# A change to a kernel

A Trainium2 kernel in Tile for eight cores. Each change is traced through the code before it is run; then its result is given, and at the end why.

## The inputs

From the reference program:

~~~python
D_MODEL = 1024
BATCH = 1
SEQ = 256
DEPTH = 2
N_MIXERS = 2
N_HEADS = 16
HEAD_DIM = D_MODEL // N_HEADS
D_ATTN = N_HEADS * HEAD_DIM
DILATED_GROUPS = ((128, 1), (512, 4), (2048, 16))
N_GROUPS = len(DILATED_GROUPS)
BLOCK = 128
D_FF = 7 * D_MODEL // 2
N_EXPERTS = 8
TOP_K = 2
RMS_EPS = 1e-6
kernel_name = 'hybrid_dilated_stickbreaking_moe'
_drawn_inputs = setup_float32
def setup_float32(seed: int = 0) -> dict:
    key = jax.random.key(0)
    ks = jax.random.split(key, 14)
    n_a = (DEPTH + 1) // 2
    n_b = DEPTH // 2
    def w(k, shape, fan_in):
        return jax.random.normal(k, shape, jnp.float32) * (fan_in ** -0.5)
    return {
        'x': jax.random.normal(ks[0], (BATCH, SEQ, D_MODEL), jnp.float32),
        'mix_norm': 1.0 + 0.02 * jax.random.normal(ks[1], (DEPTH, D_MODEL), jnp.float32),
        'ffn_norm': 1.0 + 0.02 * jax.random.normal(ks[2], (DEPTH, D_MODEL), jnp.float32),
        'dil_w_in': w(ks[3], (n_a, D_MODEL, N_GROUPS * 3 * D_ATTN), D_MODEL),
        'dil_w_out': w(ks[4], (n_a, D_ATTN, D_MODEL), D_ATTN),
        'sb_w_qkv': w(ks[5], (n_b, D_MODEL, 3 * D_ATTN), D_MODEL),
        'sb_w_out': w(ks[6], (n_b, D_ATTN, D_MODEL), D_ATTN),
        'ffn_w_gate_up': w(ks[7], (n_a, D_MODEL, 2 * D_FF), D_MODEL),
        'ffn_w_down': w(ks[8], (n_a, D_FF, D_MODEL), D_FF),
        'moe_w_router': w(ks[9], (n_b, D_MODEL, N_EXPERTS), D_MODEL),
        'moe_w_gate_up': w(ks[10], (n_b, N_EXPERTS, D_MODEL, 2 * D_FF), D_MODEL),
        'moe_w_down': w(ks[11], (n_b, N_EXPERTS, D_FF, D_MODEL), D_FF),
        'final_norm': 1.0 + 0.02 * jax.random.normal(ks[12], (D_MODEL,), jnp.float32),
    }
def setup_float32(seed=0):
    import zlib
    import numpy as np
    out = dict(_drawn_inputs(seed))
    spreads = {}
    factors = {}
    for name, (base, spread) in spreads.items():
        noise = np.random.default_rng([zlib.crc32(name.encode()), seed]).standard_normal(out[name].shape)
        drawn = base * np.exp(spread * noise) if base else spread * noise
        out[name] = __import__('jax').numpy.asarray(drawn.astype(out[name].dtype))
    for name, factor in factors.items():
        out[name] = (out[name] * factor).astype(out[name].dtype)
    return out
def setup_inputs():
    return {k: jnp.asarray(v).astype(jnp.bfloat16) for k, v in setup_float32(0).items()}
~~~

## The kernel

This version passes the check below. Lines that stand in the diff are not repeated here, as marked.

~~~python
import numpy as np
import ml_dtypes
from concourse import mybir
# ... lines 4 to 9 stand in the diff
ALL = [list(range(8))]
NEG = -1e30
EPS = 1e-6
def input_shard_spec():
    m = ("core_a", "core_b", "hbm")
    return {
        "moe_w_gate_up": (None, m, None, None),
        "moe_w_down": (None, m, None, None),
        "dil_w_out": (None, m, None),
        "sb_w_out": (None, m, None),
        "ffn_w_down": (None, m, None),
    }
def _consts():
    bf = ml_dtypes.bfloat16
    i = np.arange(128)
    ident = np.eye(128, dtype=np.float32)
    maskT = np.where(i[:, None] < i[None, :], 0.0, NEG).astype(np.float32)
    ntri = np.where(i[:, None] >= i[None, :], -1.0, 0.0).astype(np.float32)
    none_ = -np.ones((128, 128), np.float32)
    mean = np.full((128, 128), 1.0 / 1024, np.float32)
    ones = np.ones((128, 128), np.float32)
    sut = np.where(i[:, None] < i[None, :], 1.0, 0.0).astype(np.float32)
    cst = np.stack([ident, maskT, ntri, none_, mean, ones, sut], 1).astype(bf)
    sl = 2.0 ** (-8.0 * np.arange(1, 17) / 16)
    mb = np.zeros((8, 128, 2, 2, 3, 128), np.float32)
    for o in range(2):
        rel = o * 128 + i[:, None] - i[None, :]
        for g, dil in enumerate((1, 4, 16)):
            ok = (rel >= 0) & (rel % dil == 0)
            if g == 0:
                ok &= rel <= 128
            for hd in range(16):
                mb[hd // 2, :, hd % 2, o, g] = np.where(ok, -sl[hd] * rel, NEG)
    mb = mb.reshape(8 * 128, 2 * 2 * 384).astype(bf)
    onehot = np.zeros((8, 128, 8), np.float32)
    for e in range(8):
        onehot[e, :, e] = 1
    onehot = onehot.reshape(1024, 8)
    iota = np.broadcast_to(np.arange(256, dtype=np.float32), (128, 256)).copy()
    return cst, mb, onehot, iota
def kernel(tc, ins, outs):
# ... lines 51 to 56 stand in the diff
    oh_d = nc.inline_tensor(oh_np)
    iota_d = nc.inline_tensor(iota_np)
# ... lines 59 to 177 stand in the diff
            V.tensor_scalar(out=xn[:, b, :], in0=xt[:, b, :], scalar1=rs0[:, b:b + 1], scalar2=None, op0=OP.mult)
        with tc.psum_pool(name="pt", bufs=1) as PT:
            gps = PT.tile([128, 128], BF, name="gps")
            T.transpose(gps[:], graw[:], ident)
            V.tensor_copy(gT[:], gps[:, 0:40].rearrange("p (a f) -> p a f", a=5))
            for f in range(8):
                tp = PT.tile([128, 256], BF, name="tp", tag="tp", bufs=4)
                for b in range(2):
                    T.transpose(tp[:, b * 128:(b + 1) * 128], xn[:, b, f * 128:(f + 1) * 128], ident)
                if f % 2 == 0:
# ... lines 188 to 217 stand in the diff
                        else:
                            evac(g, kT[:, g, :], ps[:, 0:256])
                sc = []
                for h in range(2):
                    qh = (qA, qB)[h]
                    s_ = PA.tile([128, 3, 512], F32, name="sc", tag="sc", bufs=2)
                    for bank, (o, qb, kb) in enumerate(((0, 0, 0), (1, 1, 0), (0, 1, 1))):
                        T.matmul(s_[:, bank, 0:384], ident, mb[:, h, o, :], start=True, stop=False)
                        for g in range(3):
                            T.matmul(s_[:, bank, g * 128:(g + 1) * 128], qh[:, g, qb * 128:(qb + 1) * 128],
                                     kT[:, g, kb * 128:(kb + 1) * 128], start=False, stop=(g == 2))
# ... lines 229 to 295 stand in the diff
                    else:
                        V.tensor_copy(kS[:], ps[:, 0:256])
                zts, lts = [], []
                for rep in range(2):
                    for h in range(2):
                        qh = (qA, qB)[h][:, 0, :]
                        zt = PB.tile([128, 512], F32, name="zt", tag="zt", bufs=4)
                        T.matmul(zt[:, 0:256], kS[:, 0:128], qh, start=True, stop=False)
                        T.matmul(zt[:, 256:384], kS[:, 128:256], qh[:, 128:256], start=False, stop=False)
# ... lines 305 to 344 stand in the diff
                    T.matmul(ms[0:32, 0:1], sq[:, f, :], mean[:, 0:1], start=(f == 0), stop=(f == 7))
                lg = PB.tile([128, 512], F32, name="lg", tag="mm")
                for f in range(8):
                    T.matmul(lg[0:32, 0:8], hg[:, f, :], wr[:, f, :], start=(f == 0), stop=(f == 7))
                rstd = P.tile([32, 1], F32, name="rstdr")
                rms_rstd(rstd[:], ms[0:32, 0:1])
                for j in range(2):
                    tp = PB.tile([32, 512], BF, name="xtp", tag="mm")
                    for i in range(4):
                        T.transpose(tp[:, i * 128:(i + 1) * 128], hg16[:, j * 4 + i, :], ident)
                    V.tensor_scalar(out=xtok[:, j * 512:(j + 1) * 512], in0=tp[:], scalar1=rstd[:], scalar2=None, op0=OP.mult)
                all_gather(6, xall[:], xtok[:], "R (b t) f -> S (R t) b f", {"b": 2, "t": 16})
                lgs = P.tile([32, 8], F32, name="lgs")
                V.tensor_scalar(out=lgs[:], in0=lg[0:32, 0:8], scalar1=rstd[:], scalar2=None, op0=OP.mult)
                top = P.tile([32, 8], F32, name="top")
                V.max(out=top[:], in_=lgs[:])
                tw = P.tile([32, 2], F32, name="tw")
# ... lines 362 to 368 stand in the diff
                V.reciprocal(tr[:], te1[:])
                V.tensor_tensor(out=tw[:, 1:2], in0=te[:], in1=tr[:], op=OP.mult)
                V.tensor_tensor(out=tw[:, 0:1], in0=tr[:], in1=tw[:, 1:2], op=OP.subtract)
                g2 = P.tile([32, 8], F32, name="g2")
                V.tensor_scalar(out=g2[:], in0=lgs[:], scalar1=top[:, 1:2], scalar2=tw[:, 1:2], op0=OP.is_ge, op1=OP.mult)
# ... lines 374 to 379 stand in the diff
                ge = P.tile([128, 2], F32, name="ge")
                V.tensor_reduce(out=ge[:], in_=ge8[:], axis=AX.X, op=OP.add)
# ... lines 382 to 442 stand in the diff
                    T.matmul(ms[0:32, 0:1], sqf[:, f, :], mean[:, 0:1], start=(f == 0), stop=(f == 7))
                rstf = P.tile([32, 1], F32, name="rstf")
                rms_rstd(rstf[:], ms[0:32, 0:1])
                for j in range(2):
                    tp = PB.tile([32, 512], BF, name="ftp", tag="mm")
                    for i in range(4):
                        T.transpose(tp[:, i * 128:(i + 1) * 128], hgf[:, j * 4 + i, :], ident)
                    V.tensor_scalar(out=yfin[:, j * 512:(j + 1) * 512], in0=tp[:], scalar1=rstf[:], scalar2=None, op0=OP.mult)
                all_gather(8, yall[:], yfin[:], "R (b t) f -> S (R t) b f", {"b": 2, "t": 16})
        ov = out[0, :, :].rearrange("(r b t) f -> b r t f", r=8, b=2)
        for b in range(2):
            nc.sync.dma_start(out=ov[b], in_=yall[:, b, :])
~~~

## The check

Each version is built for the chip and then run in the instruction-level simulator with its race detector on. The run must end, and the outputs must be finite and agree with the reference within bounds. A version can fail by a data race, a semaphore race, a deadlock, NaN or inf, wrong values, a read of memory that it has not written, or a refusal by the build. The simulator fills memory that was never written with NaN and refuses most reads of bytes that still belong to an earlier tile. Tile gives a tile its slot at its first write; tiles of one tag take their slots in the order in which the code first writes them, while other ready work may be reordered; a deadlock over slots is found when the kernel is built.

## Change 1, to the kernel above

~~~diff
--- before.py
+++ after.py
@@ -4,6 +4,7 @@
 import concourse.bass as bass
 BF = mybir.dt.bfloat16
 F32 = mybir.dt.float32
+I32 = mybir.dt.int32
 AF = mybir.ActivationFunctionType
 OP = mybir.AluOpType
 AX = mybir.AxisListType
@@ -51,6 +52,7 @@
     nc = tc.nc
     out = outs[0]
     V, S, T, G = nc.vector, nc.scalar, nc.tensor, nc.gpsimd
+    ET = mybir.EngineType
     cst_np, mb_np, oh_np, iota_np = _consts()
     cst_d = nc.inline_tensor(cst_np)
     mb_d = nc.inline_tensor(mb_np)
@@ -59,119 +61,190 @@
     pid = nc.sync.partition_id()
     with tc.sbuf_pool(name="w", bufs=1) as W, tc.sbuf_pool(name="s", bufs=1) as P:
         x = ins["x"]
-        xt = P.tile([128, 2, 1024], BF, name="xt")
-        xo = P.tile([128, 1024], BF, name="xo")
-        cst = P.tile([128, 7, 128], BF, name="cst")
+        class Region:
+            def __init__(self, m, nm):
+                self.t = W.tile([128, 4096], BF, name=f"{nm}{m}", tag=f"wg{m}")
+                self.o = 0
+            def cut(self, shape, dt=BF):
+                n = int(np.prod(shape[1:])) * (2 if dt == F32 else 1)
+                ap = self.t[0:shape[0], self.o:self.o + n]
+                self.o += n
+                assert self.o <= 4096
+                if dt == F32:
+                    ap = ap.bitcast(F32)
+                if len(shape) == 3:
+                    ap = ap.rearrange("p (a b) -> p a b", a=shape[1])
+                if len(shape) == 4:
+                    ap = ap.rearrange("p (a b c) -> p a b c", a=shape[1], b=shape[2])
+                return ap
+        Z7, Z8, Z9, Z10, Z11, Z12, Z13 = (Region(m, "z") for m in range(7, 14))
+        xt = Z13.cut([128, 2, 1024])
+        xn = Z13.cut([128, 2, 1024])
+        hnT = Z12.cut([128, 8, 256])
+        junk = Z12.cut([128, 1024])
+        xo = Z12.cut([128, 1024])
+        prs = [Z11.cut([128, 3, 384]) for _ in range(2)]
+        mb = Z11.cut([128, 2, 2, 384])
+        yT = Z11.cut([128, 256])
+        pts = [Z10.cut([128, 3, 384]) for _ in range(2)]
+        kT = Z10.cut([128, 3, 256])
+        dgs = [Z10.cut([128, 2, 128]) for _ in range(2)]
+        qA, qB = (Z9.cut([128, 3, 256]) for _ in range(2))
+        vA, vB = (Z9.cut([128, 2, 3, 128]) for _ in range(2))
+        kS, vS, yT2 = (Z9.cut([128, 256]) for _ in range(3))
+        zms = [Z8.cut([128, 384], F32) for _ in range(2)]
+        zxs, sps, ats = ([Z8.cut([128, 384]) for _ in range(2)] for _ in range(3))
+        hid = Z7.cut([112, 4, 256])
+        fsg = [Z7.cut([112, 256], F32) for _ in range(4)]
+        idt = P.tile([128, 128], BF, name="idt")
+        cst = P.tile([128, 6, 128], BF, name="cst")
         graw = P.tile([128, 128], BF, name="graw")
-        mb = P.tile([128, 2, 2, 384], BF, name="mb")
         oh = P.tile([128, 8], F32, name="oh")
         iota = P.tile([128, 256], F32, name="iota")
         wr16 = P.tile([128, 8, 8], BF, name="wr16")
-        win = W.tile([128, 3, 3, 8, 128], BF, name="win")
-        wo = W.tile([128, 1024], BF, name="wo")
-        fgu = W.tile([128, 2, 8, 448], BF, name="fgu")
-        fd = W.tile([112, 4, 1024], BF, name="fd")
-        sqkv = W.tile([128, 3, 8, 128], BF, name="sqkv")
-        so = W.tile([128, 1024], BF, name="so")
+        slab0 = W.tile([128, 7, 1024], BF, name="slab0", tag="sl0")
+        slab1 = W.tile([128, 2, 8, 448], BF, name="slab1", tag="sl1")
+        slab2 = W.tile([128, 7, 1024], BF, name="slab2", tag="sl2")
+        slab3 = W.tile([128, 7, 1024], BF, name="slab3", tag="sl3")
+        def win(g, q):
+            c = q * 3 + g
+            sl = slab0[:, c, :] if c < 7 else slab2[:, c - 7, :]
+            return sl.rearrange("p (k c) -> p k c", k=8)
+        wo = slab2[:, 2, :]
+        fd = slab2[0:112, 3:7, :]
+        fgu = slab1
+        def sqkv(q):
+            return slab3[:, q, :].rearrange("p (k c) -> p k c", k=8)
+        so = slab3[:, 3, :]
         V.memset(xo[:], 0.0)
         V.memset(graw[:], 0.0)
-        dma = nc.sync.dma_start
+        SYNC = mybir.DependencyInfo(mybir.DependencyClass.Sync, mybir.DependencyReason.DATA)
+        def dma(**kw):
+            return tc.keep_in_program_order(nc.sync.dma_start(**kw))
+        def act_set(name):
+            tc.keep_in_program_order(S.preload_act_table_set(name))
+        LNEXP, SILU = "natural_log_exp_and_others", "silu_and_others"
+        act_set(LNEXP)
         for b in range(2):
             dma(out=xt[:, b, :], in_=x[0, b * 128:(b + 1) * 128, :])
-        dma(out=cst[:], in_=cst_d[:, :, :])
+        dma(out=idt[:], in_=cst_d[:, 0, :])
         dma(out=graw[0:16, :], in_=ins["mix_norm"].rearrange("l (f p) -> (l f) p", p=128))
         dma(out=graw[16:32, :], in_=ins["ffn_norm"].rearrange("l (f p) -> (l f) p", p=128))
         dma(out=graw[32:40, :], in_=ins["final_norm"].rearrange("(f p) -> f p", p=128))
+        w_in = ins["dil_w_in"]
+        def load_win(g, q):
+            dma(out=win(g, q), in_=w_in[0, :, bass.ds(pid * 128 + (g * 3072 + q * 1024), 128)].rearrange("(k p) c -> p k c", p=128))
+        for g in range(3):
+            for q in range(2):
+                load_win(g, q)
+        dma(out=mb[:], in_=mb_d[bass.ds(pid * 128, 128), :].rearrange("p (h o f) -> p h o f", h=2, o=2))
+        for g in range(3):
+            load_win(g, 2)
+        dma(out=wo, in_=ins["dil_w_out"][0, :, :])
         dma(out=xo[0:32, :], in_=x[0, bass.ds(pid * 32, 32), :])
-        w_in = ins["dil_w_in"]
-        for q in range(3):
-            for g in range(3):
-                dma(out=win[:, g, q, :, :],
-                    in_=w_in[0, :, bass.ds(pid * 128 + (g * 3072 + q * 1024), 128)].rearrange("(k p) c -> p k c", p=128))
-        dma(out=mb[:], in_=mb_d[bass.ds(pid * 128, 128), :].rearrange("p (h o f) -> p h o f", h=2, o=2))
-        dma(out=wo[:], in_=ins["dil_w_out"][0, :, :])
+        dma(out=cst[:], in_=cst_d[:, 1:7, :])
         wgu = ins["ffn_w_gate_up"]
-        for u in range(2):
-            dma(out=fgu[:, u, :, :], in_=wgu[0, :, bass.ds(pid * 448 + u * 3584, 448)].rearrange("(k p) c -> p k c", p=128))
-        dma(out=fd[:], in_=ins["ffn_w_down"][0, :, :].rearrange("(j p) f -> p j f", p=112))
-        wq = ins["sb_w_qkv"]
-        for q in range(3):
-            dma(out=sqkv[:, q, :, :], in_=wq[0, :, bass.ds(pid * 128 + q * 1024, 128)].rearrange("(k p) c -> p k c", p=128))
-        dma(out=so[:], in_=ins["sb_w_out"][0, :, :])
-        dma(out=oh[:], in_=oh_d[bass.ds(pid * 128, 128), :])
-        dma(out=iota[:], in_=iota_d[:, :])
-        dma(out=wr16[:], in_=ins["moe_w_router"][0, :, :].rearrange("(k p) e -> p k e", p=128))
-        ident, maskT, ntri, none_, mean, ones, sut = (cst[:, j, :] for j in range(7))
+        for kh in range(2):
+            for u in range(2):
+                dma(out=fgu[:, u, kh * 4:(kh + 1) * 4, :],
+                    in_=wgu[0, kh * 512:(kh + 1) * 512, bass.ds(pid * 448 + u * 3584, 448)].rearrange("(k p) c -> p k c", p=128))
+        dma(out=fd, in_=ins["ffn_w_down"][0, :, :].rearrange("(j p) f -> p j f", p=112))
+        wq, mw, md = ins["sb_w_qkv"], ins["moe_w_gate_up"], ins["moe_w_down"]
+        stream = []
+        for q in (1, 0, 2):
+            stream.append((1.46, lambda q=q: dma(
+                out=sqkv(q), in_=wq[0, :, bass.ds(pid * 128 + q * 1024, 128)].rearrange("(k p) c -> p k c", p=128))))
+        stream.append((0.8, lambda: dma(out=so, in_=ins["sb_w_out"][0, :, :])))
+        stream.append((0.5, lambda: [
+            dma(out=oh[:], in_=oh_d[bass.ds(pid * 128, 128), :]),
+            dma(out=iota[:], in_=iota_d[:, :]),
+            dma(out=wr16[:], in_=ins["moe_w_router"][0, :, :].rearrange("(k p) e -> p k e", p=128))][0]))
+        wg = {}
+        def ld_wg(m, u, kh):
+            if m not in wg:
+                wg[m] = W.tile([128, 2, 8, 256], BF, name=f"wg{m}", tag=f"wg{m}")
+            return dma(out=wg[m][:, u, kh * 4:(kh + 1) * 4, :],
+                       in_=mw[0, 0, kh * 512:(kh + 1) * 512, u * 3584 + m * 256:u * 3584 + (m + 1) * 256].rearrange("(k p) c -> p k c", p=128))
+        for m in range(14):
+            for u in range(2):
+                for kh in range(2):
+                    stream.append((0.8, lambda m=m, u=u, kh=kh: ld_wg(m, u, kh)))
+        wd = {}
+        def ld_wd(m, kq):
+            if m not in wd:
+                wd[m] = W.tile([128, 28, 256], BF, name=f"wd{m}", tag=f"sl{m}")
+            return dma(out=wd[m][:, kq * 7:(kq + 1) * 7, :],
+                       in_=md[0, 0, kq * 896:(kq + 1) * 896, m * 256:(m + 1) * 256].rearrange("(k p) c -> p k c", p=128))
+        for m in range(4):
+            for kq in range(4):
+                stream.append((1.4, lambda m=m, kq=kq: ld_wd(m, kq)))
+        def pump(us, after=None):
+            first = True
+            while stream and us > 0:
+                t, th = stream.pop(0)
+                d = th()
+                if first and after is not None:
+                    tc.add_manual_dep(d.ins, after.ins.name, SYNC)
+                first = False
+                us -= t
+        maskT, ntri, none_, mean, ones, sut = (cst[:, j, :] for j in range(6))
+        ident = idt[:]
         hT = P.tile([128, 8, 32], F32, name="hT")
         gT = P.tile([128, 5, 8], F32, name="gT")
-        hnT = P.tile([128, 8, 256], BF, name="hnT")
         ev = [P.tile([128, 8, 256], BF, name=f"ev{j}") for j in range(2)]
-        rs = [P.tile([128, 8, 256], BF, name=f"rs{j}") for j in range(2)]
+        rs = P.tile([128, 8, 256], BF, name="rs")
+        part = P.tile([128, 8, 256], BF, name="part")
         hn16 = [P.tile([128, 256], BF, name=f"hn16_{j}") for j in range(2)]
         xtok = P.tile([32, 1024], BF, name="xtok")
-        xall = P.tile([128, 2, 1024], BF, name="xall")
+        xall = ev[0][:].rearrange("p (b r) f -> p b (r f)", b=2)
         gate = P.tile([32, 8], F32, name="gate")
         gall = P.tile([128, 2, 8], F32, name="gall")
-        yfin = P.tile([32, 1024], BF, name="yfin")
-        yall = P.tile([128, 2, 1024], BF, name="yall")
-        parts = [P.tile([128, 8, 256], BF, name=f"part{j}") for j in range(2)]
-        qA = P.tile([128, 3, 256], BF, name="qA")
-        qB = P.tile([128, 3, 256], BF, name="qB")
-        vA = P.tile([128, 2, 3, 128], BF, name="vA")
-        vB = P.tile([128, 2, 3, 128], BF, name="vB")
+        yfin = xtok
+        yall = ev[1][:].rearrange("p (b r) f -> p b (r f)", b=2)
+        eps = P.tile([128, 1], F32, name="eps")
+        G.memset(eps[:], EPS)
         G.memset(qA[64:128], 0.0)
         G.memset(qB[0:64], 0.0)
         G.memset(vA[:, :, :, 64:128], 0.0)
         G.memset(vB[:, :, :, 0:64], 0.0)
-        wr = P.tile([128, 8, 8], F32, name="wr")
-        V.tensor_copy(wr[:], wr16[:])
-        eps = P.tile([128, 1], F32, name="eps")
-        G.memset(eps[:], EPS)
+        sgs = [P.tile([128, 256], F32, name=f"msg{i}") for i in range(2)]
+        for i in range(2):
+            G.memset(sgs[i][:], 0.0)
+        last = {}
         def rms_rstd(outt, ms):
             n = outt.shape[0]
             tmp = P.tile(list(outt.shape), F32, name="rtmp", tag="rtmp", bufs=2)
-            S.activation(tmp[:], ms, AF.Ln, bias=eps[0:n])
-            S.activation(outt, tmp[:], AF.Exp, scale=-0.5)
+            last["ln"] = S.activation(tmp[:], ms, AF.Ln, bias=eps[0:n])
+            last["rstd"] = S.activation(outt, tmp[:], AF.Exp, scale=-0.5)
         def add_res(r):
             V.tensor_tensor(out=hT[:].rearrange("p f t -> p (f t)"), in0=hT[:].rearrange("p f t -> p (f t)"), in1=r, op=OP.add)
         def owner_norm(ps_pool, gi, out16):
-            sq = P.tile([128, 8, 32], BF, name=f"sq{gi}")
+            sq = P.tile([128, 8, 32], BF, name=f"sq{gi}", tag="sq")
             V.tensor_tensor(out=sq[:], in0=hT[:], in1=hT[:], op=OP.mult)
-            hg = P.tile([128, 8, 32], F32, name=f"hg{gi}")
+            hg = P.tile([128, 8, 32], F32, name=f"hg{gi}", tag="hg")
             G.tensor_tensor(out=hg[:], in0=hT[:], in1=gT[:, gi, :].unsqueeze(2).to_broadcast([128, 8, 32]), op=OP.mult)
             ms = ps_pool.tile([128, 512], F32, name=f"ms{gi}", tag="mm")
             for f in range(8):
                 T.matmul(ms[:, 0:32], mean, sq[:, f, :], start=(f == 0), stop=(f == 7))
-            rstd = P.tile([128, 32], F32, name=f"rstd{gi}")
+            rstd = P.tile([128, 32], F32, name=f"rstd{gi}", tag="rstd")
             rms_rstd(rstd[:], ms[:, 0:32])
             V.tensor_tensor(out=out16.rearrange("p (f t) -> p f t", f=8), in0=hg[:],
                             in1=rstd[:].unsqueeze(1).to_broadcast([128, 8, 32]), op=OP.mult)
         def evac(i, o, inn):
-            if i % 2 == 0:
-                V.tensor_copy(o, inn)
-            else:
-                S.copy(o, inn)
-        def put_part(ps_pool, lhs, rhs, nk, part_t, perm=None):
+            return V.tensor_copy(o, inn) if i % 2 == 0 else S.copy(o, inn)
+        def put_part(ps_pool, lhs, rhs, nk, part_t):
+            evs = []
             for j in range(4):
-                ps = ps_pool.tile([128, 512], F32, name=f"po{j}", tag="mm")
+                ps = ps_pool.tile([128, 512], F32, name="po", tag="mm")
                 for ff in range(2):
                     f = 2 * j + ff
                     for k in range(nk):
                         T.matmul(ps[:, ff * 256:(ff + 1) * 256], lhs(k, f), rhs(k), start=(k == 0), stop=(k == nk - 1))
                 dst = part_t.rearrange("p s (f t) -> p f s t", f=8)[:, 2 * j:2 * j + 2]
-                if perm is None:
-                    src = ps[:].rearrange("p (f s t) -> p f s t", f=2, s=8)
-                    evac(j, dst, src)
-                else:
-                    for ff in range(2):
-                        src = ps[:, ff * 256:(ff + 1) * 256].rearrange("p (b s t) -> p s b t", b=2, s=8)
-                        d = dst[:, ff].rearrange("p s (b t) -> p s b t", b=2)
-                        evac(j, d, src)
-        junk = P.tile([128, 1024], BF, name="junk")
-        junk2 = P.tile([128, 1024], BF, name="junk2")
+                evs.append(evac(j, dst, ps[:].rearrange("p (f s t) -> p f s t", f=2, s=8)))
+            return evs
         ss = P.tile([128, 2], F32, name="ss")
         rs0 = P.tile([128, 2], F32, name="rs0")
-        xn = P.tile([128, 2, 1024], BF, name="xn")
         for b in range(2):
             S.activation(junk[:], xt[:, b, :], AF.Square, scale=1.0 / 32, accum_out=ss[:, b:b + 1])
             rms_rstd(rs0[:, b:b + 1], ss[:, b:b + 1])
@@ -188,30 +261,25 @@
                     V.tensor_scalar(out=hnT[:, f, :], in0=tp[:], scalar1=gT[:, 0, f:f + 1], scalar2=None, op0=OP.mult)
                 else:
                     S.activation(hnT[:, f, :], tp[:], AF.Copy, scale=gT[:, 0, f:f + 1])
-            for f in range(8):
-                tp = PT.tile([128, 256], BF, name="tp", tag="tp", bufs=4)
-                T.transpose(tp[:, 0:128], xo[:, f * 128:(f + 1) * 128], ident)
-                V.tensor_copy(hT[:, f, :], tp[:, 0:32])
-        shared = [rs[j][:] for j in range(2)] + [ev[0][:], ev[1][:], xall[:], gall[:], yall[:]]
+        shared = [rs[:]] + [e[:] for e in ev] + [gall[:]]
         with tc.collective(replica_groups=ALL, shared_outs=shared, sems=9) as cc:
             sems = list(cc.sems)
-            def reduce_scatter(j, pool):
-                inc = cc.remote_dma_broadcast_einops(rs[j % 2][:], parts[j % 2][:], remote_sem=sems[j], rearrange="R p S f -> S p R f")
-                cc.wait_inc(sems[j], inc, acquire=[rs[j % 2][:]])
+            def exchange_sum(j, pool):
+                inc = cc.remote_dma_broadcast_einops(rs[:], part[:], remote_sem=sems[j], rearrange="R p S f -> S p R f")
+                cc.wait_inc(sems[j], inc, acquire=[rs[:]])
                 ps = pool.tile([128, 512], F32, name="rsum", tag="mm")
                 for r in range(8):
-                    T.matmul(ps[:, 0:256], ident, rs[j % 2][:, r, :], start=(r == 0), stop=(r == 7))
+                    T.matmul(ps[:, 0:256], ident, rs[:, r, :], start=(r == 0), stop=(r == 7))
                 add_res(ps[:, 0:256])
             def all_gather(j, dst, src, pat, sizes=None):
                 inc = cc.remote_dma_broadcast_einops(dst, src, remote_sem=sems[j], repeat=pat, sizes=sizes)
                 cc.wait_inc(sems[j], inc, acquire=[dst])
-            kT = P.tile([128, 3, 256], BF, name="kT")
             with tc.psum_pool(name="pa", bufs=1) as PA:
-                for q in range(2):
-                    for g in range(3):
+                for g in range(3):
+                    for q in range(2):
                         ps = PA.tile([128, 512], F32, name="qk", tag="mm", bufs=2)
                         for k in range(8):
-                            T.matmul(ps[:, 0:256], win[:, g, q, k, :], hnT[:, k, :], start=(k == 0), stop=(k == 7))
+                            T.matmul(ps[:, 0:256], win(g, q)[:, k, :], hnT[:, k, :], start=(k == 0), stop=(k == 7))
                         if q == 0:
                             V.tensor_scalar(out=qA[0:64, g, :], in0=ps[0:64, 0:256], scalar1=0.125, scalar2=None, op0=OP.mult)
                             S.activation(qB[64:128, g, :], ps[64:128, 0:256], AF.Copy, scale=0.125)
@@ -229,67 +297,71 @@
                     sc.append(s_)
                 for b in range(2):
                     ps = PA.tile([128, 512], F32, name="vps", tag="mm", bufs=2)
-                    for k in range(8):
-                        T.matmul(ps[:, 0:384], hnT[:, k, b * 128:(b + 1) * 128], win[:, :, 2, k, :], start=(k == 0), stop=(k == 7))
+                    for g in range(3):
+                        for k in range(8):
+                            T.matmul(ps[:, g * 128:(g + 1) * 128], hnT[:, k, b * 128:(b + 1) * 128], win(g, 2)[:, k, :],
+                                     start=(k == 0), stop=(k == 7))
                     pv = ps[:, 0:384].rearrange("p (g c) -> p g c", g=3)
                     V.tensor_copy(vA[:, b, :, 0:64], pv[:, :, 0:64])
                     S.copy(vB[:, b, :, 64:128], pv[:, :, 64:128])
-                pts = []
                 for h in range(2):
                     s_ = sc[h]
                     nmx = P.tile([128, 2], F32, name=f"nmx{h}")
                     z = P.tile([128, 2], F32, name=f"z{h}")
-                    pr = P.tile([128, 3, 384], BF, name=f"pr{h}")
-                    V.tensor_reduce(out=nmx[:, 0:1], in_=s_[:, 0, 0:384], axis=AX.X, op=OP.max, negate=True)
-                    V.tensor_reduce(out=nmx[:, 1:2], in_=s_[:, 1:3, 0:384], axis=AX.XY, op=OP.max, negate=True)
-                    S.activation(pr[:, 0, :], s_[:, 0, 0:384], AF.Exp, bias=nmx[:, 0:1], accum_out=z[:, 0:1])
-                    S.activation(pr[:, 1:3, :], s_[:, 1:3, 0:384], AF.Exp, bias=nmx[:, 1:2], accum_out=z[:, 1:2])
                     rz = P.tile([128, 2], F32, name=f"rz{h}")
-                    V.reciprocal(rz[:], z[:])
-                    dg = P.tile([128, 2, 128], BF, name=f"dg{h}")
-                    for j in range(2):
+                    pr, dg = prs[h], dgs[h]
+                    for j, bk in enumerate((slice(0, 1), slice(1, 3))):
+                        V.tensor_reduce(out=nmx[:, j:j + 1], in_=s_[:, bk, 0:384], axis=AX.XY, op=OP.max, negate=True)
+                        S.activation(pr[:, bk, :], s_[:, bk, 0:384], AF.Exp, bias=nmx[:, j:j + 1], accum_out=z[:, j:j + 1])
+                        V.reciprocal(rz[:, j:j + 1], z[:, j:j + 1])
                         V.tensor_scalar(out=dg[:, j, :], in0=ident, scalar1=rz[:, j:j + 1], scalar2=None, op0=OP.mult)
                     tp = PA.tile([128, 3, 512], F32, name="ptp", tag="sc", bufs=2)
-                    pt = P.tile([128, 3, 384], BF, name=f"pt{h}")
+                    pt = pts[h]
                     for g in range(3):
                         for bank in range(3):
                             T.matmul(tp[:, g, bank * 128:(bank + 1) * 128], pr[:, bank, g * 128:(g + 1) * 128],
                                      dg[:, min(bank, 1), :], start=True, stop=True)
-                        evac(g, pt[:, g, :], tp[:, g, 0:384])
-                    pts.append(pt)
+                        evac(g + h, pt[:, g, :], tp[:, g, 0:384])
                 yps = PA.tile([128, 512], F32, name="yps", tag="mm", bufs=2)
                 for h in range(2):
                     vh = (vA, vB)[h]
                     for g in range(3):
                         T.matmul(yps[:, 0:256], vh[:, 0, g, :], pts[h][:, g, 0:256], start=(h == 0 and g == 0), stop=False)
                         T.matmul(yps[:, 128:256], vh[:, 1, g, :], pts[h][:, g, 256:384], start=False, stop=(h == 1 and g == 2))
-                yT = P.tile([128, 256], BF, name="yT")
                 V.tensor_copy(yT[:], yps[:, 0:256])
             with tc.psum_pool(name="pb", bufs=4) as PB:
-                put_part(PB, lambda k, f: wo[:, f * 128:(f + 1) * 128], lambda k: yT[:], 1, parts[0][:])
-                reduce_scatter(0, PB)
+                e = put_part(PB, lambda k, f: wo[:, f * 128:(f + 1) * 128], lambda k: yT[:], 1, part[:])
+                for f in range(8):
+                    tp = PB.tile([128, 256], BF, name="tpo", tag="zt", bufs=4)
+                    T.transpose(tp[:, 0:128], xo[:, f * 128:(f + 1) * 128], ident)
+                    V.tensor_copy(hT[:, f, :], tp[:, 0:32])
+                pump(2.5, e[0])
+                exchange_sum(0, PB)
                 owner_norm(PB, 2, hn16[0][:])
+                act_set(SILU)
+                pump(7, last["rstd"])
                 all_gather(4, ev[0][:], hn16[0][:], "R p f -> S p R f")
-                hid = P.tile([112, 4, 256], BF, name="hid")
                 rhs0 = ev[0][:].rearrange("p r (f t) -> p f r t", f=8)
                 for j in range(4):
                     gu = PB.tile([112, 2, 256], F32, name="gu", tag="mm")
                     for u in range(2):
                         for k in range(8):
                             T.matmul(gu[:, u, :], fgu[:, u, k, j * 112:(j + 1) * 112], rhs0[:, k], start=(k == 0), stop=(k == 7))
-                    sg = P.tile([112, 256], F32, name=f"sg{j}")
+                    sg = fsg[j]
                     S.activation(sg[:], gu[:, 0, :], AF.Silu)
                     V.tensor_tensor(out=hid[:, j, :], in0=sg[:], in1=gu[:, 1, :], op=OP.mult)
-                put_part(PB, lambda k, f: fd[:, k, f * 128:(f + 1) * 128], lambda k: hid[:, k, :], 4, parts[1][:])
-                reduce_scatter(1, PB)
+                e = put_part(PB, lambda k, f: fd[:, k, f * 128:(f + 1) * 128], lambda k: hid[:, k, :], 4, part[:])
+                pump(2.5, e[1])
+                act_set(LNEXP)
+                exchange_sum(1, PB)
                 owner_norm(PB, 1, hn16[1][:])
+                pump(7, last["rstd"])
                 all_gather(5, ev[1][:], hn16[1][:], "R p f -> S p R f")
-                kS = P.tile([128, 256], BF, name="kS")
                 rhs1 = ev[1][:].rearrange("p r (f t) -> p f r t", f=8)
-                for q in range(2):
+                for q in (1, 0):
                     ps = PB.tile([128, 512], F32, name="qk2", tag="mm")
                     for k in range(8):
-                        T.matmul(ps[:, 0:256], sqkv[:, q, k, :], rhs1[:, k], start=(k == 0), stop=(k == 7))
+                        T.matmul(ps[:, 0:256], sqkv(q)[:, k, :], rhs1[:, k], start=(k == 0), stop=(k == 7))
                     if q == 0:
                         V.tensor_scalar(out=qA[0:64, 0, :], in0=ps[0:64, 0:256], scalar1=0.125, scalar2=None, op0=OP.mult)
                         S.activation(qB[64:128, 0, :], ps[64:128, 0:256], AF.Copy, scale=0.125)
@@ -305,40 +377,43 @@
                         T.matmul(zt[:, 0:128], ident, maskT, start=False, stop=False)
                         T.matmul(zt[:, 256:384], ident, maskT, start=False, stop=(rep == 0))
                         (zts, lts)[rep].append(zt)
+                for h in range(2):
+                    zm, zx, sp = zms[h], zxs[h], sps[h]
+                    V.tensor_scalar(out=zm[:], in0=zts[h][:, 0:384], scalar1=60.0, scalar2=None, op0=OP.min)
+                    V.tensor_scalar(out=zx[:], in0=zts[h][:, 0:384], scalar1=60.0, scalar2=60.0, op0=OP.max, op1=OP.subtract)
+                    S.activation(zm[:], zm[:], AF.Exp)
+                    S.activation(sp[:], zm[:], AF.Ln, bias=1.0)
+                    for w_ in (zx, sp):
+                        T.matmul(lts[h][:, 0:256], ntri, w_[:, 0:256], start=False, stop=False)
+                        T.matmul(lts[h][:, 128:256], none_, w_[:, 256:384], start=False, stop=False)
+                        T.matmul(lts[h][:, 256:384], ntri, w_[:, 256:384], start=False, stop=(w_ is sp))
                 ps = PB.tile([128, 512], F32, name="vps2", tag="mm")
                 for k in range(8):
-                    T.matmul(ps[:, 0:256], sqkv[:, 2, k, :], rhs1[:, k], start=(k == 0), stop=(k == 7))
-                vS = P.tile([128, 256], BF, name="vS")
+                    T.matmul(ps[:, 0:256], sqkv(2)[:, k, :], rhs1[:, k], start=(k == 0), stop=(k == 7))
                 V.tensor_copy(vS[:], ps[:, 0:256])
                 vtp = PB.tile([128, 2, 128], BF, name="vtp", tag="mm")
                 for b in range(2):
                     T.transpose(vtp[:, b, :], vS[:, b * 128:(b + 1) * 128], ident)
                 V.tensor_copy(vA[:, :, 0, 0:64], vtp[:, :, 0:64])
                 V.tensor_copy(vB[:, :, 0, 64:128], vtp[:, :, 64:128])
-                atts = []
-                for h in range(2):
-                    sp = P.tile([128, 384], BF, name=f"sp{h}")
-                    S.activation(sp[:], zts[h][:, 0:384], AF.Softplus)
-                    T.matmul(lts[h][:, 0:256], ntri, sp[:, 0:256], start=False, stop=False)
-                    T.matmul(lts[h][:, 128:256], none_, sp[:, 256:384], start=False, stop=False)
-                    T.matmul(lts[h][:, 256:384], ntri, sp[:, 256:384], start=False, stop=True)
                 yps = PB.tile([128, 512], F32, name="yps2", tag="mm")
                 for h in range(2):
-                    at = P.tile([128, 384], BF, name=f"at{h}")
+                    at = ats[h]
                     S.activation(at[:], lts[h][:, 0:384], AF.Exp)
                     vh = (vA, vB)[h]
                     T.matmul(yps[:, 0:256], vh[:, 0, 0, :], at[:, 0:256], start=(h == 0), stop=False)
                     T.matmul(yps[:, 128:256], vh[:, 1, 0, :], at[:, 256:384], start=False, stop=(h == 1))
-                yT2 = P.tile([128, 256], BF, name="yT2")
                 V.tensor_copy(yT2[:], yps[:, 0:256])
-                put_part(PB, lambda k, f: so[:, f * 128:(f + 1) * 128], lambda k: yT2[:], 1, parts[0][:])
-                reduce_scatter(2, PB)
-                sq = P.tile([128, 8, 32], BF, name="sqr")
+                e = put_part(PB, lambda k, f: so[:, f * 128:(f + 1) * 128], lambda k: yT2[:], 1, part[:])
+                pump(2.5, e[0])
+                exchange_sum(2, PB)
+                wr = P.tile([128, 8, 8], F32, name="wr")
+                V.tensor_copy(wr[:], wr16[:])
+                sq = P.tile([128, 8, 32], BF, name="sqr", tag="sq")
                 V.tensor_tensor(out=sq[:], in0=hT[:], in1=hT[:], op=OP.mult)
-                hg = P.tile([128, 8, 32], F32, name="hgr")
-                gb = gT[:, 3, :].unsqueeze(2).to_broadcast([128, 8, 32])
-                V.tensor_tensor(out=hg[:], in0=hT[:], in1=gb, op=OP.mult)
-                hg16 = P.tile([128, 8, 32], BF, name="hg16")
+                hg = P.tile([128, 8, 32], F32, name="hgr", tag="hg")
+                V.tensor_tensor(out=hg[:], in0=hT[:], in1=gT[:, 3, :].unsqueeze(2).to_broadcast([128, 8, 32]), op=OP.mult)
+                hg16 = P.tile([128, 8, 32], BF, name="hg16", tag="hg16")
                 V.tensor_copy(hg16[:], hg[:])
                 ms = PB.tile([128, 512], F32, name="msr", tag="mm")
                 for f in range(8):
@@ -362,7 +437,8 @@
                 td = P.tile([32, 1], F32, name="td")
                 V.tensor_tensor(out=td[:], in0=top[:, 0:1], in1=top[:, 1:2], op=OP.subtract)
                 te = P.tile([32, 1], F32, name="te")
-                S.activation(te[:], td[:], AF.Exp, scale=-1.0)
+                r_ = S.activation(te[:], td[:], AF.Exp, scale=-1.0)
+                pump(1000, r_)
                 te1 = P.tile([32, 1], F32, name="te1")
                 V.tensor_scalar(out=te1[:], in0=te[:], scalar1=1.0, scalar2=None, op0=OP.add)
                 tr = P.tile([32, 1], F32, name="tr")
@@ -374,7 +450,12 @@
                 g1 = P.tile([32, 8], F32, name="g1")
                 V.tensor_scalar(out=g1[:], in0=lgs[:], scalar1=top[:, 0:1], scalar2=tw[:, 0:1], op0=OP.is_ge, op1=OP.mult)
                 V.tensor_tensor(out=gate[:], in0=g1[:], in1=g2[:], op=OP.add)
+                act_set(SILU)
                 all_gather(7, gall[:], gate[:], "R (b t) e -> S (R t) b e", {"b": 2, "t": 16})
+            with tc.psum_pool(name="pm", bufs=2) as PB:
+                gus = [PB.tile([128, 2, 256], F32, name=f"mgu{i}", bufs=1) for i in range(4)]
+                for i in range(4):
+                    V.memset(gus[i][:, 1, :], 0.0)
                 ge8 = P.tile([128, 2, 8], F32, name="ge8")
                 V.tensor_tensor(out=ge8[:], in0=gall[:], in1=oh[:].unsqueeze(1).to_broadcast([128, 2, 8]), op=OP.mult)
                 ge = P.tile([128, 2], F32, name="ge")
@@ -382,61 +463,100 @@
                 sel = P.tile([128, 2], F32, name="sel")
                 V.tensor_scalar(out=sel[:], in0=ge[:], scalar1=0.0, scalar2=None, op0=OP.is_gt)
                 sel16 = P.tile([128, 2], BF, name="sel16")
-                V.tensor_copy(sel16[:], sel[:])
+                V.tensor_scalar(out=sel16[:], in0=ge[:], scalar1=0.0, scalar2=None, op0=OP.is_gt)
                 pps = PB.tile([128, 512], F32, name="pps", tag="mm")
-                T.matmul(pps[:, 0:2], sut, sel16[:], start=True, stop=False)
+                T.matmul(pps[:, 2:3], ones, sel16[:, 0:1], start=True, stop=False)
+                T.matmul(pps[:, 2:3], ones, sel16[:, 1:2], start=False, stop=False)
+                T.matmul(pps[:, 0:2], sut, sel16[:], start=False, stop=False)
                 T.matmul(pps[:, 1:2], ones, sel16[:, 0:1], start=False, stop=True)
+                ci = P.tile([1, 4], I32, name="ci")
+                V.tensor_scalar(out=ci[:, 0:1], in0=pps[0:1, 2:3], scalar1=1.0, scalar2=None, op0=OP.max)
                 pos = P.tile([128, 2], F32, name="pos")
                 V.tensor_copy(pos[:], pps[:, 0:2])
+                big = P.tile([1, 1], F32, name="big")
+                V.tensor_scalar(out=big[:], in0=pps[0:1, 2:3], scalar1=128.0, scalar2=None, op0=OP.is_gt)
+                V.tensor_scalar(out=ci[:, 1:2], in0=big[:], scalar1=255.0, scalar2=1.0, op0=OP.mult, op1=OP.add)
+                V.tensor_scalar(out=ci[:, 2:3], in0=big[:], scalar1=127.0, scalar2=1.0, op0=OP.mult, op1=OP.add)
+                engs = {ET.PE: T, ET.Activation: S, ET.DVE: V}
+                why = "the token count and the two extents derived from it are computed in 1..256"
+                nN = nc.values_load(ci[0:1, 0:1], engines=tuple(engs), min_val=1, max_val=256, skip_runtime_bounds_check_because=why)
+                rN, rF = {}, {}
+                for en, eng in engs.items():
+                    rN[en] = eng.shape_register(0)
+                    eng.move_shape([rN[en]], [[(1, nN)]])
+                def dyn(ap, en, r=None):
+                    return ap.shape_from_register((r or rN)[en])
                 C = 256
                 Sel = P.tile([128, 2, C], BF, name="Sel")
                 SelG = P.tile([128, 2, C], BF, name="SelG")
                 for b in range(2):
                     V.tensor_scalar(out=Sel[:, b, :], in0=iota[:], scalar1=pos[:, b:b + 1], scalar2=sel[:, b:b + 1], op0=OP.is_equal, op1=OP.mult)
-                    V.tensor_scalar(out=SelG[:, b, :], in0=iota[:], scalar1=pos[:, b:b + 1], scalar2=ge[:, b:b + 1], op0=OP.is_equal, op1=OP.mult)
-                SelT = P.tile([128, 2, 256], BF, name="SelT")
-                for cb in range(2):
-                    tp = PB.tile([128, 512], BF, name="stp", tag="mm")
-                    for b in range(2):
-                        T.transpose(tp[:, b * 128:(b + 1) * 128], SelG[:, b, cb * 128:(cb + 1) * 128], ident)
-                    V.tensor_copy(SelT[:, cb, :], tp[:, 0:256])
-                xe = P.tile([128, 8, C], BF, name="xe")
+                xe = ev[1]
                 for f in range(8):
                     ps = PB.tile([128, 512], F32, name="xps", tag="mm")
                     for b in range(2):
-                        T.matmul(ps[:, 0:C], xall[:, b, f * 128:(f + 1) * 128], Sel[:, b, :], start=(b == 0), stop=(b == 1))
-                    evac(f, xe[:, f, :], ps[:, 0:C])
-                mw = ins["moe_w_gate_up"]
-                md = ins["moe_w_down"]
-                hd = P.tile([128, 28, C], BF, name="hd")
-                CW = 256
-                for m in range(3584 // CW):
-                    wt = W.tile([128, 2, 8, CW], BF, name="wg", tag="wg", bufs=2)
+                        T.matmul(dyn(ps[:, 0:C], ET.PE), xall[:, b, f * 128:(f + 1) * 128], dyn(Sel[:, b, :], ET.PE), start=(b == 0), stop=(b == 1))
+                    if f % 2 == 0:
+                        V.tensor_copy(dyn(xe[:, f, :], ET.DVE), dyn(ps[:, 0:C], ET.DVE))
+                    else:
+                        S.activation(dyn(xe[:, f, :], ET.Activation), dyn(ps[:, 0:C], ET.Activation), AF.Copy)
+                for b in range(2):
+                    V.tensor_scalar(out=SelG[:, b, :], in0=iota[:], scalar1=pos[:, b:b + 1], scalar2=ge[:, b:b + 1], op0=OP.is_equal, op1=OP.mult)
+                SelT = P.tile([128, 2, 256], BF, name="SelT")
+                hd = [ev[0][:, j, :] for j in range(8)]
+                for j in range(28):
+                    if j == 8:
+                        Y2 = Region(2, "y")
+                        hd += [Y2.cut([128, 256]) for _ in range(16)]
+                        Y3 = Region(3, "y")
+                        hd += [Y3.cut([128, 256]) for _ in range(4)]
+                        Y0 = Region(0, "y")
+                        yT8 = Y0.cut([128, 8, 256])
+                        ye = Y0.cut([128, 2, 1024])
+                        G.memset(yT8, 0.0)
+                        G.memset(ye[:, 1, :], 0.0)
+                    if j == 4:
+                        for cb in range(2):
+                            tp = PB.tile([128, 512], BF, name="stp", tag="zt", bufs=2)
+                            for b in range(2):
+                                T.transpose(tp[:, b * 128:(b + 1) * 128], SelG[:, b, cb * 128:(cb + 1) * 128], ident)
+                            V.tensor_copy(SelT[:, cb, :], tp[:, 0:256])
+                        nT = nc.values_load(ci[0:1, 1:2], engines=(ET.PE,), min_val=1, max_val=256, skip_runtime_bounds_check_because=why)
+                        nF = nc.values_load(ci[0:1, 2:3], engines=(ET.PE, ET.Activation), min_val=1, max_val=128, skip_runtime_bounds_check_because=why)
+                        for en in (ET.PE, ET.Activation):
+                            rF[en] = engs[en].shape_register(1)
+                            engs[en].move_shape([rF[en]], [[(1, nF)]])
+                        rT = T.shape_register(2)
+                        T.move_shape([rT], [[(1, nT)]])
+                    wt = wg[j // 2]
+                    gu = gus[j % 4]
                     for u in range(2):
-                        dma(out=wt[:, u], in_=mw[0, 0, :, u * 3584 + m * CW:u * 3584 + (m + 1) * CW].rearrange("(k p) c -> p k c", p=128))
-                    for jj in range(CW // 128):
-                        j = m * (CW // 128) + jj
-                        gu = PB.tile([128, 2, 256], F32, name="mgu", tag="mm")
-                        for u in range(2):
-                            for k in range(8):
-                                T.matmul(gu[:, u, :], wt[:, u, k, jj * 128:(jj + 1) * 128], xe[:, k, :], start=(k == 0), stop=(k == 7))
-                        sg = P.tile([128, 256], F32, name="msg", tag="msg", bufs=2)
-                        S.activation(sg[:], gu[:, 0, :], AF.Silu)
-                        V.tensor_tensor(out=hd[:, j, :], in0=sg[:], in1=gu[:, 1, :], op=OP.mult)
-                ye = P.tile([128, 2, 1024], BF, name="ye")
-                for m in range(4):
-                    wdt = W.tile([128, 28, 256], BF, name="wd", tag="wd", bufs=1)
-                    dma(out=wdt[:], in_=md[0, 0, :, m * 256:(m + 1) * 256].rearrange("(k p) c -> p k c", p=128))
-                    for cb in range(2):
-                        ps = PB.tile([128, 512], F32, name="yd", tag="mm")
-                        for k in range(28):
-                            T.matmul(ps[:, 0:256], hd[:, k, cb * 128:(cb + 1) * 128], wdt[:, k, :], start=(k == 0), stop=(k == 27))
-                        evac(cb, ye[:, cb, m * 256:(m + 1) * 256], ps[:, 0:256])
-                put_part(PB, lambda k, f: ye[:, k, f * 128:(f + 1) * 128], lambda k: SelT[:, k, :], 2, parts[1][:], perm=True)
-                reduce_scatter(3, PB)
-                sqf = P.tile([128, 8, 32], BF, name="sqf")
+                        for k in range(8):
+                            T.matmul(dyn(gu[:, u, :], ET.PE), wt[:, u, k, (j % 2) * 128:(j % 2 + 1) * 128], dyn(xe[:, k, :], ET.PE), start=(k == 0), stop=(k == 7))
+                    sg = sgs[j % 2]
+                    S.activation(dyn(sg[:], ET.Activation), dyn(gu[:, 0, :], ET.Activation), AF.Silu)
+                    V.tensor_tensor(out=hd[j], in0=sg[:], in1=gu[:, 1, :], op=OP.mult)
+                dst_all = part[:].rearrange("p s (f t) -> p f s t", f=8)
+                for f in range(8):
+                    ps = PB.tile([128, 512], F32, name="yd", tag="mm")
+                    for k in range(28):
+                        T.matmul(dyn(ps[:, 0:256], ET.PE), wd[f // 2][:, k, (f % 2) * 128:(f % 2 + 1) * 128], dyn(hd[k], ET.PE), start=(k == 0), stop=(k == 27))
+                    V.tensor_copy(dyn(yT8[:, f, :], ET.DVE), dyn(ps[:, 0:256], ET.DVE))
+                    fs = slice(f * 128, (f + 1) * 128)
+                    tp = PB.tile([128, 2, 256], F32, name="ytp", tag="zt", bufs=2)
+                    T.matmul(tp[:, 0, 0:128], yT8[:, f, 0:128], ident, start=True, stop=True)
+                    S.copy(ye[:, 0, fs], tp[:, 0, 0:128])
+                    T.matmul(dyn(tp[:, 1, 0:128], ET.PE, rF), yT8[:, f, 128:256], dyn(ident, ET.PE, rF), start=True, stop=True)
+                    S.activation(dyn(ye[:, 1, fs], ET.Activation, rF), dyn(tp[:, 1, 0:128], ET.Activation, rF), AF.Copy)
+                    ps = PB.tile([128, 512], F32, name="sc2", tag="zt", bufs=2)
+                    T.matmul(ps[:, 0:256], ye[:, 0, fs], SelT[:, 0, :], start=True, stop=False)
+                    T.matmul(ps[:, 0:256].shape_from_register(rT), ye[:, 1, fs], SelT[:, 1, :].shape_from_register(rT), start=False, stop=True)
+                    evac(f, dst_all[:, f].rearrange("p s (b t) -> p s b t", b=2), ps[:, 0:256].rearrange("p (b s t) -> p s b t", b=2, s=8))
+                act_set(LNEXP)
+                exchange_sum(3, PB)
+                sqf = P.tile([128, 8, 32], BF, name="sqf", tag="sq")
                 V.tensor_tensor(out=sqf[:], in0=hT[:], in1=hT[:], op=OP.mult)
-                hgf = P.tile([128, 8, 32], BF, name="hgf")
+                hgf = P.tile([128, 8, 32], BF, name="hgf", tag="hg16")
                 V.tensor_tensor(out=hgf[:], in0=hT[:], in1=gT[:, 4, :].unsqueeze(2).to_broadcast([128, 8, 32]), op=OP.mult)
                 ms = PB.tile([128, 512], F32, name="msf", tag="mm")
                 for f in range(8):
~~~

### Trace

1. The diff in order.
 - I32 and `ET` are added.
 - Scratch tiles become cuts of Regions Z7..Z13 on tags wg7..wg13. Weights move to slab0..3 on tags sl0..sl3.
 - DMAs become `dma(...)` kept in program order, with a `stream`/`pump` prefetch. `act_set` preloads are added.
 - `rs` and `part` become single buffers. `xall` and `yall` become views of ev[0] and ev[1], and `yfin` becomes `xtok`.
 - The `hT` fill moves into pool pb under tag zt.
 - The QKV loops are reordered, the softmax's reciprocal is split by query block, and Softplus becomes min/max/Exp/Ln.
 - The router pumps the remaining stream.
 - The MoE runs in a new pool pm with register shapes nN, nF and nT. Scatter is done per f.

2. Region sizes, in bf16 elements against 4096.
 - Z13: 2048+2048=4096. Z12: 2048+1024+1024=4096. Z11: 2×1152+1536+256=4096.
 - Z10: 2304+768+512=3584. Z9: 4×768+3×256=3840.
 - Z8: 2×768 (F32) + 6×384=3840. Z7: 1024+4×512=3072.
 - Y2: 16×256=4096. Y3: 1024. Y0: 2048+2048=4096.
 Every assert holds. F32 cuts start at even offsets, so the element alignment of the Trainium skill's SBUF page is met.

3. Space. W holds 14×8192 + 4×14336 = 172032 B. In P, `ev`, `rs` and `part` take 16384; `xtok`, `sgs` and `hn16` 5120; `cst`, `idt`, `iota` and `graw` 3072; Sel, SelG and SelT 3072; `hT`, `hg`, `sq` and `hg16` 3072; the rest is near 2 KiB. The total is about 200 KiB against roughly 208 KiB usable, so more than 5 KiB remains.

4. PSUM banks. pt: 1+4. pa: 2+2×3=8. pb: mm 4 and zt 4. pm: four `mgu{i}` with bufs=1, mm 2, zt 2, making 8. The comprehension's tiles have distinct names, and all four are live at once. The `rs{j}` list of the kernel above, in a bufs=1 pool, has the same form with both tiles live at once, and that kernel passes, so the tag follows the name.

5. Does a streamed weight take a slot whose Region is still to be read? Stream items cost 1.46×3, 0.8, 0.5, then 0.8 each.
 - pump 2.5 takes 2 items.
 - pump 7 takes 1.46+0.8+0.5 and then 6 wg items.
 - The next three pumps take 4, 9 and 4.
 That makes 23 wg items, reaching m=5. So wg6..wg13 and all of wd come at `pump(1000, r_)`. By then the code has issued the last readers: Z7's `hid` (FFN output), Z8's `ats`, Z9's `yT2` (put_part for `so`), Z10..Z13 earlier. Slab readers win, wo, fd, fgu, sqkv and so are also issued. Each new tile waits only on earlier instructions, so no cycle forms. The manual dependencies point at `e[0]`, `e[1]`, `rstd` and `r_`, all issued before their pump.

6. Y tiles. At j=8, Y2 follows wg2 (read at j=4,5), Y3 follows wg3 (j=6,7) and Y0 follows wg0 (j=0,1). Their first writes are `hd[8]`, `hd[24]` and `G.memset(yT8, 0.0)`, all later than those readers. GpSimd touches SBUF only.

7. Can a peer overwrite the single `rs` before it is read? Part j+1 on core A needs gather 4 (j=0), 5 (j=1) or 6/7 (j=2) from every core. Core B sends that gather only after its rsum matmuls, `add_res` and norm. The chain closes for all three reuses. `part` is rewritten locally after its send; that rewrite also depends on gathers which follow receipt by all peers.

8. The `ev` views. Gather 6 into ev[0] follows exchange 2, which each peer feeds after its FFN reads of `rhs0`. `hd[0..7]` overwrite ev[0] after the xps matmuls have read `xall`, a tracked write-after-read. Gather 8 into ev[1] follows exchange 3, whose parts depend on all 28 `xe` passes. `yfin` overwrites `xtok` after gather 6 has been sent and used.

9. Weights. `win(g,q)` uses c=q*3+g: 0..6 in slab0, 7 and 8 in slab2 rows 0 and 1; wo is row 2, fd rows 3..6. Loader and readers use the same function. The v matmuls run three start groups in one bank, one after another; the PSUM page says start clears bits and not data, so finished columns survive. `idt` takes plane 0 and `cst` planes 1..6, and the names unpack in that order.

10. The Softplus rewrite: ln(1+exp(min(z,60))) + (max(z,60)−60) equals softplus. At the mask's −1e30, exp gives 0 and ln(1) gives 0, while zx gives 0. No infinity arises. `lts` gets both terms and stop only on `sp`. Would `bias=1.0` be refused? The Trainium skill allows immediate bias; nothing printed contradicts it.

11. Counts in `pps`: start on column 2 clears the bank's bits. Column 2 accumulates b0+b1, columns 0:2 then meet clear bits and overwrite, and column 1 adds the b0 total. ci[0]=max(n,1). `big` gives extents 1/256 and 1/128.

12. Are bytes past n read unwritten? xps, `xe` and yd are written and read with the same n. `gu[:,1,:]` is read in full by V, but `V.memset(gus[i][:, 1, :], 0.0)` zeroed it. `sg[:]` is read in full after `G.memset(sgs[i][:], 0.0)`; the Silu writes only n columns. So `hd[j]` is fully written, with zeros past n. `gu[:,0,:]` is read only to n.

13. The scatter. `yT8` is zeroed and V writes n columns; the full reads are defined. If n≤128, nF=1: one column of `tp[:,1]` is written and copied, its value zero, and the rest of `ye[:,1]` is memset zero. nT=1 then adds zero to one column. If n>128 the extents are 128 and 256, the full product. `SelT` is transposed from SelG at j=4, before use. The source "p (b s t) -> p s b t" matches dst "p s (b t) -> p s b t".

14. Register use: rN, rF and rT have indices 0, 1 and 2, each set once after its `values_load`, so no later rewrite can spoil an earlier user. Whether the scheduler orders `move_shape` before users rests on the builder. Activation tables: whether the preloads are hints in placement rests on the builder too; the Trainium skill says that a back-end pass loads the set before each activation that needs it.

15. Moved `hT` fill: tpo tiles in zt are read by V before `add_res` in code order; `xo` is loaded and memset earlier. `wr16`, `oh` and `iota` are loaded in the second pump, before use.

16. Forecast: no fault was followed to failure. The riskiest new access is V's full-width read of `sg` and `gu[:,1,:]` beyond the n columns; the two memsets close it. Next is the single `rs`, closed by the intervening gathers. Residual doubt lies in builder behaviour around shape registers. A pass is expected.

Verdict before the run: it passes the check (chance of passing: 84 in 100).

### Result

The version passed the check.

## Why change 1 passed

A near version read memory that it had not written, or went out of bounds:

~~~text
concourse.bass_interp.WorkerFailure: Worker process crashed during simulation: 1 (exit code 1), 2 (exit code 1), 3 (exit code 1), 4 (exit code 1), 5 (exit code 1), 6 (exit code 1), 7 (exit code 1), 8 (exit code 1)
Worker 1 raised RuntimeError: Attempt to read data for psum tensor mgu_1009 (id: 74) accessed memory that's potentially conflicting with
- po_786 (line 238, id: 59)
(The other workers' errors are in this exception's `raised`, and on stderr.)
~~~

From that version to this one (the hunks that bear on the fault; one other is left out):

~~~diff
--- before.py
+++ after.py
@@ -453,4 +453,8 @@
                 act_set(SILU)
                 all_gather(7, gall[:], gate[:], "R (b t) e -> S (R t) b e", {"b": 2, "t": 16})
+            with tc.psum_pool(name="pm", bufs=2) as PB:
+                gus = [PB.tile([128, 2, 256], F32, name=f"mgu{i}", bufs=1) for i in range(4)]
+                for i in range(4):
+                    V.memset(gus[i][:, 1, :], 0.0)
                 ge8 = P.tile([128, 2, 8], F32, name="ge8")
                 V.tensor_tensor(out=ge8[:], in0=gall[:], in1=oh[:].unsqueeze(1).to_broadcast([128, 2, 8]), op=OP.mult)
@@ -511,7 +515,8 @@
                         ye = Y0.cut([128, 2, 1024])
                         G.memset(yT8, 0.0)
+                        G.memset(ye[:, 1, :], 0.0)
                     if j == 4:
                         for cb in range(2):
-                            tp = PB.tile([128, 512], BF, name="stp", tag="zt", bufs=4)
+                            tp = PB.tile([128, 512], BF, name="stp", tag="zt", bufs=2)
                             for b in range(2):
                                 T.transpose(tp[:, b * 128:(b + 1) * 128], SelG[:, b, cb * 128:(cb + 1) * 128], ident)
@@ -525,5 +530,5 @@
                         T.move_shape([rT], [[(1, nT)]])
                     wt = wg[j // 2]
-                    gu = PB.tile([128, 2, 256], F32, name="mgu", tag="mm")
+                    gu = gus[j % 4]
                     for u in range(2):
                         for k in range(8):
~~~

The easiest break is the full-width product `in0=sg[:], in1=gu[:, 1, :]`: the matmuls into `gu` pass through `dyn(...)` and write only nN of 256 columns. This version takes `gu` from `gus[j % 4]`, four dedicated pm tiles, each zeroed by `V.memset(gus[i][:, 1, :], 0.0)`. Later matmuls rewrite only the same first nN columns, so the rest stay zero. `gu[:, 0, :]` is read only to nN, and `sg` past nN is zero from `G.memset(sgs[i][:], 0.0)`. Hence `hd[j]` is fully defined.

In the near version `gu` was a fresh tile of tag mm with no memset. The message names tensor mgu and po: the columns past nN still belonged to a `po` tile of `put_part`, which had filled its bank. The message does not name the reading instruction, but `gu` has only two readers: the Silu, cut to nN columns that the matmuls wrote, and this V product, which reads all 256, so the refused read is the V product's. The rule, that the simulator refuses most reads of bytes that still belong to an earlier tile, comes from the account of the simulator under The check, and the message shows this read refused.

The same pattern stood in `ye[:, 1, fs]`: S writes rF columns, while the sc2 matmul reads all 128 as its stationary operand. `G.memset(ye[:, 1, :], 0.0)` closes it; the near version lacks that line, and its failure there is not run, since mgu stopped it first. The four mgu banks plus mm 2 and zt 2 make 8.

On a chip. No chip run of this version is shown, and a pass in the simulator leaves that open.

The trace in hindsight. No step's conclusion is false here, but step 5 misstates one number: it prices every later stream item at 0.8, while the sixteen `wd` items cost 1.4 each; they all come in `pump(1000, r_)`, so its counts stand. Step 12 decided it, naming both memsets behind the V product; step 13 adds the one for `ye`. Recounted and right: the Region sums of step 2, 172032 B in step 3, the 8 banks of pm in step 4, and the 23 wg items before `pump(1000, r_)` in step 5. Step 4 (tag follows name) leaned on builder behaviour, as did step 14 (`move_shape` ordered before its users, preloads as placement hints). The pass settles the tags and the register order for this run in the simulator: the build accepted the tags and space, and the shape registers and `bias=1.0` gave right values. It does not show whether the preloads are only placement hints.

To carry over. When matmuls or activations are cut to a runtime extent, check every full-width reader of their outputs: either cut the reader to the same extent, as the readers of `xe` are here, or have the columns past the extent written (here with zero) in that same tile, which a rotating tag does not keep.
